# Expert weight streaming: paired ring buffers loaded by one DMA per matrix after the first quad, with a matching matmul order

A Trainium2 kernel in raw Bass, reviewed for correctness before it was run.

## The reference

~~~python
import math
import jax, jax.numpy as jnp
from jax import lax
import numpy as np
D_MODEL = 2048
BATCH = 1
SEQ = 256
DEPTH = 1
CHUNK = 64
D_MIX = D_MODEL
HEAD_DIM = 128
LRU_HEADS = 6
D_LRU = LRU_HEADS * HEAD_DIM
CONV_A = 4
LRU_C = 8.0
CONV_GROUPS = 4
D_CONV = CONV_GROUPS * HEAD_DIM
CONV_B = 3
SB_HEADS = 6
D_SB = SB_HEADS * HEAD_DIM
Q_BLOCK = 128
IN_SPLIT_SIZES = (D_LRU, D_LRU, D_CONV, D_CONV, D_CONV, D_SB, D_SB, D_SB)
D_IN = 2 * D_LRU + 3 * D_CONV + 3 * D_SB
N_GROUPS = 4
EXPERTS_PER_GROUP = 8
N_EXPERTS = N_GROUPS * EXPERTS_PER_GROUP
TOP_K = 2
D_EXPERT = 512
ROW_BLOCK = 128
EPS = 1e-6
kernel_name = 'hymba_style_rglru_shortconv_stickbreak_hiermoe'
def rmsnorm(x, g):
    xf = x.astype(jnp.float32)
    y = xf * lax.rsqrt(jnp.mean(xf * xf, axis=-1, keepdims=True) + EPS)
    return (y * g.astype(jnp.float32)).astype(x.dtype)
def causal_depthwise_conv(x, w):
    k = w.shape[0]
    return lax.conv_general_dilated(x, w[:, None, :].astype(x.dtype), window_strides=(1,),
                                    padding=[(k - 1, 0)],
                                    dimension_numbers=('NWC', 'WIO', 'NWC'),
                                    feature_group_count=x.shape[-1])
def _linear_combine(c1, c2):
    a1, b1 = c1
    a2, b2 = c2
    return a1 * a2, a2 * b1 + b2
def rg_lru(x, w_a, b_a, w_x, b_x, lam):
    bsz, s, _ = x.shape
    xf = x.astype(jnp.float32)
    xh = xf.reshape(bsz, s, LRU_HEADS, HEAD_DIM)
    r = jax.nn.sigmoid(jnp.einsum('bshi,hij->bshj', xh, w_a.astype(jnp.float32)).reshape(bsz, s, D_LRU)
                       + b_a.astype(jnp.float32))
    i = jax.nn.sigmoid(jnp.einsum('bshi,hij->bshj', xh, w_x.astype(jnp.float32)).reshape(bsz, s, D_LRU)
                       + b_x.astype(jnp.float32))
    log_a = -LRU_C * r * jax.nn.softplus(-lam.astype(jnp.float32))
    a = jnp.exp(log_a)
    u = jnp.sqrt(-jnp.expm1(2.0 * log_a)) * (i * xf)
    _, h = lax.associative_scan(_linear_combine, (a, u), axis=1)
    return h.astype(x.dtype)
def stick_breaking_attention(q, k, v):
    s_len = q.shape[2]
    scale = 1.0 / math.sqrt(HEAD_DIM)
    outs = []
    for blk in range(s_len // Q_BLOCK):
        start = blk * Q_BLOCK
        end = start + Q_BLOCK
        qb = q[:, :, start:end]
        kb = k[:, :, :end]
        vb = v[:, :, :end]
        z = jnp.einsum('bhqd,bhkd->bhqk', qb, kb) * scale
        t_pos = start + jnp.arange(Q_BLOCK)[:, None]
        s_pos = jnp.arange(end)[None, :]
        mask = s_pos < t_pos
        log_keep = jnp.where(mask, jax.nn.log_sigmoid(-z), 0.0)
        suffix = lax.cumsum(log_keep, axis=3, reverse=True) - log_keep
        w = jnp.where(mask, jnp.exp(jax.nn.log_sigmoid(z) + suffix), 0.0)
        outs.append(jnp.einsum('bhqk,bhkd->bhqd', w, vb))
    return jnp.concatenate(outs, axis=2)
def hierarchical_moe(h, w_rg, b_rg, w_re, b_re, w_gate, w_up, w_down):
    bsz, s, d = h.shape
    t = bsz * s
    xt = h.reshape(t, d)
    grp_logits = (xt @ w_rg).astype(jnp.float32) + b_rg.astype(jnp.float32)
    grp_prob = jax.nn.softmax(grp_logits, axis=-1)
    g_idx = jnp.argmax(grp_logits, axis=-1)
    p_g = jnp.take_along_axis(grp_prob, g_idx[:, None], axis=-1)[:, 0]
    exp_logits = ((xt @ w_re).astype(jnp.float32) + b_re.astype(jnp.float32)).reshape(t, N_GROUPS, EXPERTS_PER_GROUP)
    in_grp = jnp.take_along_axis(exp_logits, g_idx[:, None, None], axis=1)[:, 0]
    top_p, top_i = lax.top_k(jax.nn.softmax(in_grp, axis=-1), TOP_K)
    top_p = top_p / jnp.sum(top_p, axis=-1, keepdims=True)
    gates = p_g[:, None] * top_p
    expert_ids = g_idx[:, None] * EXPERTS_PER_GROUP + top_i
    tk = t * TOP_K
    flat_e = expert_ids.reshape(tk).astype(jnp.int32)
    flat_g = gates.reshape(tk)
    flat_tok = jnp.repeat(jnp.arange(t, dtype=jnp.int32), TOP_K)
    order = jnp.argsort(flat_e)
    e_sorted = flat_e[order]
    tok_sorted = flat_tok[order]
    g_sorted = flat_g[order]
    counts = jnp.zeros((N_EXPERTS,), jnp.int32).at[flat_e].add(1)
    padded = (counts + ROW_BLOCK - 1) // ROW_BLOCK * ROW_BLOCK
    starts = jnp.cumsum(counts) - counts
    pends = jnp.cumsum(padded)
    pstarts = pends - padded
    dest = pstarts[e_sorted] + (jnp.arange(tk, dtype=jnp.int32) - starts[e_sorted])
    n_blocks = -(-tk // ROW_BLOCK) + N_EXPERTS
    rows = n_blocks * ROW_BLOCK
    x_pad = jnp.zeros((rows, d), xt.dtype).at[dest].set(xt[tok_sorted])
    tok_pad = jnp.full((rows,), t, jnp.int32).at[dest].set(tok_sorted)
    gate_pad = jnp.zeros((rows,), jnp.float32).at[dest].set(g_sorted)
    block_start = jnp.arange(n_blocks, dtype=jnp.int32) * ROW_BLOCK
    block_expert = jnp.minimum(jnp.searchsorted(pends, block_start, side='right'), N_EXPERTS - 1)
    def expert_block(args):
        xb, e = args
        hid = jax.nn.silu(xb @ w_gate[e]) * (xb @ w_up[e])
        return hid @ w_down[e]
    y_pad = lax.map(expert_block, (x_pad.reshape(n_blocks, ROW_BLOCK, d), block_expert))
    y_pad = y_pad.reshape(rows, d) * gate_pad[:, None].astype(y_pad.dtype)
    out = jax.ops.segment_sum(y_pad, tok_pad, num_segments=t + 1)[:t]
    return out.reshape(bsz, s, d)
def setup_inputs(seed: int = 0) -> dict:
    key = jax.random.key(seed)
    ks = jax.random.split(key, 24)
    f32 = jnp.float32
    nrm = lambda k, shape, sc: jax.random.normal(k, shape, f32) * sc
    u = jax.random.uniform(ks[9], (DEPTH, D_LRU), f32, minval=0.9, maxval=0.999)
    sig = u ** (1.0 / LRU_C)
    lam = jnp.log(sig) - jnp.log1p(-sig)
    return {
        'x': jax.random.normal(ks[0], (BATCH, SEQ, D_MODEL), f32),
        'norm_mix': 1.0 + nrm(ks[1], (DEPTH, D_MODEL), 0.1),
        'w_in': nrm(ks[2], (DEPTH, D_MODEL, D_IN), D_MODEL ** -0.5),
        'conv_a_w': nrm(ks[3], (DEPTH, CONV_A, D_LRU), CONV_A ** -0.5),
        'conv_a_b': nrm(ks[4], (DEPTH, D_LRU), 0.02),
        'lru_wa': nrm(ks[5], (DEPTH, LRU_HEADS, HEAD_DIM, HEAD_DIM), HEAD_DIM ** -0.5),
        'lru_ba': nrm(ks[6], (DEPTH, D_LRU), 0.02),
        'lru_wx': nrm(ks[7], (DEPTH, LRU_HEADS, HEAD_DIM, HEAD_DIM), HEAD_DIM ** -0.5),
        'lru_bx': nrm(ks[8], (DEPTH, D_LRU), 0.02),
        'lru_lam': lam,
        'conv_b_w': nrm(ks[10], (DEPTH, CONV_B, D_CONV), CONV_B ** -0.5),
        'q_norm': 1.0 + nrm(ks[11], (DEPTH, HEAD_DIM), 0.1),
        'k_norm': 1.0 + nrm(ks[12], (DEPTH, HEAD_DIM), 0.1),
        'mix_norm': 1.0 + nrm(ks[13], (DEPTH, D_MIX), 0.1),
        'w_out': nrm(ks[14], (DEPTH, D_MIX, D_MODEL), D_MIX ** -0.5),
        'norm_ffn': 1.0 + nrm(ks[15], (DEPTH, D_MODEL), 0.1),
        'w_router_group': nrm(ks[16], (DEPTH, D_MODEL, N_GROUPS), D_MODEL ** -0.5),
        'b_router_group': nrm(ks[17], (DEPTH, N_GROUPS), 0.01),
        'w_router_expert': nrm(ks[18], (DEPTH, D_MODEL, N_EXPERTS), D_MODEL ** -0.5),
        'b_router_expert': nrm(ks[19], (DEPTH, N_EXPERTS), 0.01),
        'w_gate': nrm(ks[20], (DEPTH, N_EXPERTS, D_MODEL, D_EXPERT), D_MODEL ** -0.5),
        'w_up': nrm(ks[21], (DEPTH, N_EXPERTS, D_MODEL, D_EXPERT), D_MODEL ** -0.5),
        'w_down': nrm(ks[22], (DEPTH, N_EXPERTS, D_EXPERT, D_MODEL), D_EXPERT ** -0.5),
    }
def reference(x, norm_mix, w_in, conv_a_w, conv_a_b, lru_wa, lru_ba, lru_wx, lru_bx, lru_lam,
              conv_b_w, q_norm, k_norm, mix_norm, w_out, norm_ffn, w_router_group, b_router_group,
              w_router_expert, b_router_expert, w_gate, w_up, w_down):
    bsz, s, _ = x.shape
    split_idx = [int(c) for c in np.cumsum(IN_SPLIT_SIZES)[:-1]]
    for l in range(DEPTH):
        h = rmsnorm(x, norm_mix[l])
        proj = h @ w_in[l]
        xa, ga, bg, cg, xb, q, k, v = jnp.split(proj, split_idx, axis=-1)
        xa = causal_depthwise_conv(xa, conv_a_w[l]) + conv_a_b[l].astype(xa.dtype)
        ya = rg_lru(xa, lru_wa[l], lru_ba[l], lru_wx[l], lru_bx[l], lru_lam[l]) * jax.nn.gelu(ga)
        yb = bg * causal_depthwise_conv(cg * xb, conv_b_w[l])
        to_heads = lambda z: z.reshape(bsz, s, SB_HEADS, HEAD_DIM).transpose(0, 2, 1, 3).astype(jnp.float32)
        qh = to_heads(rmsnorm(q.reshape(bsz, s, SB_HEADS, HEAD_DIM), q_norm[l]))
        kh = to_heads(rmsnorm(k.reshape(bsz, s, SB_HEADS, HEAD_DIM), k_norm[l]))
        vh = to_heads(v)
        yc = stick_breaking_attention(qh, kh, vh).transpose(0, 2, 1, 3).reshape(bsz, s, D_SB).astype(x.dtype)
        y = jnp.concatenate([ya, yb, yc], axis=-1)
        y = rmsnorm(y.reshape(bsz, s, D_MIX // HEAD_DIM, HEAD_DIM), jnp.ones((HEAD_DIM,), jnp.float32))
        y = y.reshape(bsz, s, D_MIX) * mix_norm[l].astype(y.dtype)
        x = x + y @ w_out[l]
        h2 = rmsnorm(x, norm_ffn[l])
        x = x + hierarchical_moe(h2, w_router_group[l], b_router_group[l], w_router_expert[l],
                                 b_router_expert[l], w_gate[l], w_up[l], w_down[l])
    return x
_drawn_inputs = setup_inputs
def setup_inputs(seed=0):
    import zlib
    import numpy as np
    out = dict(_drawn_inputs(seed))
    spreads = {}
    factors = {'lru_ba': 8.0, 'lru_bx': 8.0, 'b_router_group': 8.0, 'b_router_expert': 4.225}
    for name, (base, spread) in spreads.items():
        noise = np.random.default_rng([zlib.crc32(name.encode()), seed]).standard_normal(out[name].shape)
        drawn = base * np.exp(spread * noise) if base else spread * noise
        out[name] = __import__('jax').numpy.asarray(drawn.astype(out[name].dtype))
    for name, factor in factors.items():
        out[name] = (out[name] * factor).astype(out[name].dtype)
    return out
~~~

## The kernel before

This version passed the check below.

Parts that the change does not touch are left out, as marked.

~~~python
from contextlib import ExitStack
import numpy as np
import concourse.bass as bass
from concourse import mybir
F32 = mybir.dt.float32
F32R = mybir.dt.float32r
BF16 = mybir.dt.bfloat16
I32 = mybir.dt.int32
ALU = mybir.AluOpType
ACT = mybir.ActivationFunctionType
AX = mybir.AxisListType.X
P = 128
EPS = 1e-6
MASKED = -1e30
LRU_C = 8.0
def hymba_layer(nc, x, norm_mix, w_in, conv_a_w, conv_a_b, lru_wa, lru_ba, lru_wx, lru_bx, lru_lam,
                conv_b_w, q_norm, k_norm, mix_norm, w_out, norm_ffn, w_router_group, b_router_group,
                w_router_expert, b_router_expert, w_gate, w_up, w_down, out):
    _, SEQ, D = x.shape
    TILES = SEQ // P
    KC = D // P
    CONV_A, D_LRU = conv_a_w.shape[1:]
    CONV_B, D_CONV = conv_b_w.shape[1:]
    HA, HB = D_LRU // P, D_CONV // P
    HC = (w_in.shape[2] - 2 * D_LRU - 3 * D_CONV) // 3 // P
    NG = w_router_group.shape[2]
    NE = w_router_expert.shape[2]
    EG = NE // NG
    F = w_gate.shape[3]
    FC = F // P
    assert (TILES, KC, FC, HA, HB, HC) == (2, 16, 4, 6, 4, 6)
    PW = 256
    PIECE = KC * PW * 4
    MIX_RING, MOE_RING = 4, 8
    BLK_XA, BLK_GA, BLK_BG = 0, HA, 2 * HA
    BLK_CG, BLK_XB = BLK_BG + HB, BLK_BG + 2 * HB
    BLK_Q = BLK_BG + 3 * HB
    BLK_K, BLK_V = BLK_Q + HC, BLK_Q + 2 * HC
# ... lines 39 to 42 left out
    N_IN = len(order)
    N_OUT = D // PW
    N_MIX = N_IN + N_OUT
    S_XA, S_V, S_GA, S_XB, S_CG, S_BG = 6, 9, 12, 15, 17, 19
    Y_ORDER = (3, 0, 1, 2)
    PARTS = 6
    SLOTS = 32
    QI = 4
    QUADS = NE // QI
    XQ = 4
    NX = XQ * QI
    NI = NE + NX + QI
    H = KC // 2
    DB = D // 4
    x_t = x[0].rearrange("(t p) d -> t p d", p=P)
    out_t = out[0].rearrange("(t p) d -> t p d", p=P)
    w_in_p = w_in[0].rearrange("(c p) n -> p c n", p=P)
    w_out_p = w_out[0].rearrange("(c p) n -> p c n", p=P)
    w_gate_p = w_gate[0].rearrange("e (p c) f -> e p c f", c=KC)
    w_up_p = w_up[0].rearrange("e (p c) f -> e p c f", c=KC)
    w_down_p = w_down[0].rearrange("e (p c) n -> e p c n", c=FC)
    with ExitStack() as ctx:
        def sem(name):
            return ctx.enter_context(nc.semaphore(name))
        base = 16512
        def at(name, shape, dt, offset):
            return nc.alloc_sbuf_tensor_at(name, [P] + shape, dt, offset=base + offset)
        o_proj = 6 * PIECE + TILES * D * 4 + 2 * KC * SEQ * 4
        w_split = at("w_split", [4, 4, 2, PW], F32R, 4 * PIECE)
        w_hi, w_lo = w_split[:, :, :, 0, :], w_split[:, :, :, 1, :]
        ring_at = [i * PIECE for i in range(6)] + [o_proj + 16 * SEQ * 4 + i * PIECE for i in range(2)]
        ring = [at(f"ring{i}", [KC * PW], F32, ring_at[i]) for i in range(MOE_RING)]
        o = 6 * PIECE
        x_acc = at("x_acc", [TILES, D], F32, o)
        conv_a = at("conv_a", [HA, SEQ], F32, o)
        lru_u = at("lru_u", [HA, SEQ], F32, o + HA * SEQ * 4)
        o += TILES * D * 4
        hT = at("hT", [KC, 2, SEQ], F32R, o)
        hT_hi, hT_lo = hT[:, :, 0, :], hT[:, :, 1, :]
        y_parts = at("y_parts", [KC, 2, SEQ], F32R, o)
        y_hi, y_lo = y_parts[:, :, 0, :], y_parts[:, :, 1, :]
        x_exp = at("x_exp", [KC, QI * SLOTS], F32, o)
        y_item = at("y_item", [2, DB], F32, o + 8192)
        give = at("give", [2, TILES, P], F32, o + 12288)
        o += KC * SEQ * 4
        gate_sb = at("gate_sb", [F], F32, o)
        up_sb = at("up_sb", [F], F32, o + 2048)
        silu_sb = at("silu_sb", [FC, SLOTS], F32, o + 4096)
        hidT = at("hidT", [FC, SLOTS], F32, o + 4608)
        pick = at("pick", [TILES, QI, SLOTS], F32, o + 5120)
        pick_gate = at("pick_gate", [TILES, QI, SLOTS], F32, o + 6144)
        rank_item = at("rank_item", [TILES, NI], F32, o + 8192)
        gate_item = at("gate_item", [TILES, NI], F32, o + 8704)
        small = at("small", [640], F32, o + 9216)
        logitsT = at("logitsT", [SEQ], F32, o + 12288)
        chosen = at("chosen", [TILES, QI, SLOTS], F32, o + 13312)
        o += KC * SEQ * 4
        h_tok = at("h_tok", [TILES, D], F32, o)
        squares_x = at("squares_x", [TILES, D], F32, o + TILES * D * 4)
        proj = at("proj", [BLK_V, SEQ], F32, o)
        x2_perm = at("x2_perm", [TILES, KC, P], F32, o)
        lru_w = at("lru_w", [2, HA, P], F32, o + BLK_BG * SEQ * 4)
        lru_a = at("lru_a", [HA, SEQ], F32, o + BLK_BG * SEQ * 4)
# ... lines 106 to 118 left out
        ones = at("ones", [P], F32, o + 512)
        w_rt = at("w_rt", [KC, NG + NE], F32, o + 1024)
        o += 1024 + KC * (NG + NE) * 4
        before = at("before", [P], BF16, o)
        ones_b = at("ones_b", [P], BF16, o + 256)
# ... lines 124 to 126 left out
        prm = at("prm", [96], F32, o + 1280)
        gain_ffn = at("gain_ffn", [KC], F32, o + 1664)
        b_rt = at("b_rt", [NG + NE], F32, o + 1728)
        desc = at("desc", [12], F32, o + 1888)
        iota_e = at("iota_e", [NX + QI + NE], F32, o + 1952)
        tab = at("tab", [2 + NX], I32, o + 2176)
        c_eps = at("c_eps", [1], F32, o + 2272)
        lru_c = at("lru_c", [HA], F32, o + 2304)
        lru_t = at("lru_t", [3, HA], F32, o + 2336)
        ssq = at("ssq", [TILES, 12], F32, o + 2432)
        sel_b = at("sel_b", [TILES, NE], BF16, o + 2528)
        squares = at("squares", [TILES, PW], F32, o + 2688)
        gain_mix = at("gain_mix", [KC], F32, o + 2688 + 2048)
        table_scratch = at("table_scratch", [8], F32, o + 2688 + 2112)
        assert base + o + 2688 + 2144 <= 229344
        scores = [scores0, scores1, scores2]
        R_CA, R_CAB = 0, CONV_A * HA
        R_BA, R_BX, R_LAM = R_CAB + HA, R_CAB + 2 * HA, R_CAB + 3 * HA
        R_CB = R_LAM + HA
        R_MIX = R_CB + CONV_B * HB
        R_Q, R_K = R_MIX + KC, R_MIX + KC + 1
        R_FFN = R_K + 1
        R_ALL = R_FFN + KC
# ... lines 150 to 157 left out
        PARS = 16 * len(prm_sources)
        ROUTER_PARS = 16 * 5
        banks = ctx.enter_context(nc.psum_tensor("banks", [P, 8, 512], F32))
        bank = [banks[:, i, :] for i in range(8)]
        AUX = 4
        HEAD_ACT = (D // 2, D // 2 + D // 8)
# ... lines 164 to 167 left out
        lru_in, x_again, out_done = sem("lru_in"), sem("x_again"), sem("out_done")
        piece_in = [sem(f"piece_in{i}") for i in range(MOE_RING)]
        consts_ready = sem("consts_ready")
        hi_ready, lo_ready = sem("hi_ready"), sem("lo_ready")
# ... lines 172 to 194 left out
        y_sq, y_norm, y_split = sem("y_sq"), sem("y_norm"), sem("y_split")
        y_hi_ready = sem("y_hi_ready")
        ssq2_ready = sem("ssq2_ready")
        x2_perm_ready = sem("x2_perm_ready")
        x2T_full, x2T_ready, x2T_used = sem("x2T_full"), sem("x2T_ready"), sem("x2T_used")
        logitsT_full, logitsT_ready = sem("logitsT_full"), sem("logitsT_ready")
        logits_full, e_ready, sub_ready = sem("logits_full"), sem("e_ready"), sem("sub_ready")
        sel_ready, rank_full = sem("sel_ready"), sem("rank_full")
        table_ready = sem("table_ready")
        piece_used = sem("piece_used")
        gate_folded, fold_full, further_done = sem("gate_folded"), sem("fold_full"), sem("further_done")
        gate_out, up_out = sem("gate_out"), sem("up_out")
        silu_ready, hid_ready = sem("silu_ready"), sem("hid_ready")
        y_out_act, y_out_dve = sem("y_out_act"), sem("y_out_dve")
        comb_full, acc_done = sem("comb_full"), sem("acc_done")
        gath_full, gath_out = sem("gath_full"), sem("gath_out")
        chosen_made, pick_ready, pick_gate_ready = sem("chosen_made"), sem("pick_ready"), sem("pick_gate_ready")
        give_full, give_ready = sem("give_full"), sem("give_ready")
        MOE_ORDER = [6, 7] + [(N_MIX + i) % MIX_RING for i in range(MIX_RING)] + [4, 5]
        MIX_USES = [len(range(i, N_MIX, MIX_RING)) for i in range(MIX_RING)] + [0] * 4
        PER_QUAD = PARTS * QI
        assert PER_QUAD % MOE_RING == 0
        def place_of(k, i):
            return MOE_ORDER[(PARTS * k + i) % MOE_RING]
        def piece_count(q, k, i):
            rounds = (PARTS * k + i) // MOE_RING + 1 + MIX_USES[place_of(k, i)]
            return q * (16 * PER_QUAD // MOE_RING) + 16 * rounds
        def half_place(q, k, part, h):
            return place_of(k, (part + 2 * h) if part < 2 else 4 + h)
        def half_landed(q, k, part, h):
            return piece_count(q, k, (part + 2 * h) if part < 2 else 4 + h)
        def half_order(q):
            return [(0, 0), (1, 0), (0, 1), (1, 1)]
        def piece_source(i, e):
            if i < 4:
                return (w_gate_p, w_up_p)[i % 2][e][:, (i // 2) * H:(i // 2 + 1) * H, :]
            return w_down_p[e][:, (i - 4) * (FC // 2):(i - 3) * (FC // 2), :]
        def first_quad(q):
            return isinstance(q, int) and q == 0
        def closing_quad(q):
            return isinstance(q, int) and q == QUADS - 1
        U_PRM = 0
        U_QK = 1
        U_Z = U_QK + HC
        U_LRU = U_Z + HC
        U_WT = U_LRU + HA
        U_PV = U_WT + HC
        U_YC = U_PV + HC // 2
        U_YA = U_YC + HC // 2
        U_YB = U_YA + HA // 2
        U_END = U_YB + HB // 2
        def aux(u):
            return bank[AUX + u % 4]
        def main_part(n):
            return banks[:, 2 * (n % 2):2 * (n % 2) + 2, 0:PW]
        def cross_part(n):
            return banks[:, 2 * (n % 2):2 * (n % 2) + 2, PW:2 * PW]
        def proj_place(n):
            if order[n] < BLK_V:
                return proj[:, order[n]:order[n] + 2, :]
            c0 = (order[n] - BLK_V) * P
            return v_tok[:, :, c0:c0 + PW]
        def y_block(c):
            return BLK_GA + c if c < HA + HB else BLK_Q + c - HA - HB
        Y_RUNS = {3: [(3, 12, 16)], 0: [(5, 0, 4)], 1: [(7, 4, 8)], 2: [(3, 10, 12), (8, 8, 10)]}
        block = ctx.enter_context(nc.Block())
        @block.sync
        def _(sp):
            for t in range(TILES):
                sp.dma_start(x_acc[:, t, :], x_t[t]).then_inc(x_in[t], 16)
            sp.dma_start(gain_rows[0:KC, :], norm_mix[0].rearrange("(c p) -> c p", p=P)).then_inc(gain_in, 16)
            def parameters():
                sp.wait_ge(consts_ready, 1)
                for r, src in prm_sources:
                    sp.dma_start(prm_rows[r:r + src.shape[0], :], src).then_inc(par_in, 16)
            def router_parameters():
# ... lines 271 to 273 left out
                sp.dma_start(b_rt[:, NG:], b_router_expert.to_broadcast([P, NE])).then_inc(router_in, 16)
                sp.dma_start(gain_ffn[:, :], norm_ffn[0].rearrange("(p c) -> p c", c=KC)).then_inc(router_in, 16)
                sp.wait_ge(hT_full, KC // 2)
                sp.dma_start(lru_w[:, 0], lru_wa[0].rearrange("h i j -> i h j")).then_inc(lru_in, 16)
                sp.dma_start(lru_w[:, 1], lru_wx[0].rearrange("h i j -> i h j")).then_inc(lru_in, 16)
            for n in range(N_MIX):
                if n >= MIX_RING:
                    sp.wait_ge(lo_ready, 4 * (n - MIX_RING) + 4)
                dst = ring[n % MIX_RING][:, :].rearrange("p (c n) -> p c n", c=KC)
                if n < N_IN:
                    src = w_in_p[:, :, order[n] * P:order[n] * P + PW]
                else:
                    src = w_out_p[:, :, (n - N_IN) * PW:(n - N_IN + 1) * PW]
                if n == 0:
                    for k in range(4):
                        sp.dma_start(dst[:, 4 * k:4 * k + 4, :], src[:, 4 * k:4 * k + 4, :]).then_inc(
                            head_w[k] if k < 3 else piece_in[0], 16)
                else:
                    sp.dma_start(dst, src).then_inc(piece_in[n % MIX_RING], 16)
                if n == 1:
                    parameters()
                if n == MIX_RING - 1:
                    router_parameters()
                if n == N_IN + 1:
                    sp.wait_ge(lru_out, 1)
                    for t in range(TILES):
                        sp.dma_start(x_acc[:, t, :], x_t[t]).then_inc(x_again, 16)
            def quad(q, n_extra=None):
                def item_pieces(k, e):
                    for i in range(PARTS):
                        m = PARTS * k + i
                        if first_quad(q) and m < 2:
                            sp.wait_ge(y_split, 4)
                        elif first_quad(q) and m < 6:
                            sp.wait_ge(lo_ready, 4 * (N_MIX - 6 + m) + 4)
                        elif first_quad(q) and m < 8:
                            sp.wait_ge(quarter_used, 4 * N_MIX)
                        else:
                            sp.wait_ge(piece_used, q * PER_QUAD + (m - MOE_RING + 1))
                        place = place_of(k, i)
                        src = piece_source(i, e)
                        sp.dma_start(ring[place][:, :].rearrange("p (c n) -> p c n", n=src.shape[2]),
                                     src).then_inc(piece_in[place], 16)
                for k in range(QI):
                    if n_extra is None:
                        item_pieces(k, q * QI + k)
                    else:
                        with sp.If(n_extra > (q - QUADS) * QI + k):
                            item_pieces(k, sp.value_load(tab[0:1, bass.ds((q - QUADS) * QI + (k + 2), 1)],
                                                         min_val=0, max_val=NE - 1))
            quad(0)
            with sp.Fori(1, QUADS - 1) as q:
                quad(q)
            quad(QUADS - 1)
            sp.wait_ge(table_ready, 1)
            n_extra = sp.value_load(tab[0:1, 0:1], min_val=0, max_val=NX - 1)
            with sp.If(n_extra > 0):
                with sp.Fori(QUADS, QUADS + XQ) as q:
                    with sp.If(n_extra > (q - QUADS) * QI):
                        quad(q, n_extra)
                sp.wait_ge(further_done, 1)
            for b in range(8):
                t, n = b // 4, b % 4
                sp.wait_ge(acc_done, (NE - 1) * 8 + (b + 1))
                sp.dma_start(out_t[t][:, n * DB:(n + 1) * DB], x_acc[:, t, n * DB:(n + 1) * DB]).then_inc(out_done, 16)
            sp.wait_ge(out_done, 16 * 8)
        @block.gpsimd
        def _(pool):
            steps = [0]
            def ordered(ins):
                steps[0] += 1
                ins.then_inc(pool_step, 1)
                pool.wait_ge(pool_step, steps[0])
            pool.memset(ident[:, :], 0.0)
            pool.memset(fold[:, :], 0.0)
            pool.memset(c_eps[:, :], EPS)
# ... lines 350 to 371 left out
            for t in range(TILES):
                pool.wait_ge(rstd1_ready, t + 1)
                for k in range(2, 4):
                    d = slice(k * D // 4, (k + 1) * D // 4)
                    pool.tensor_scalar(h_tok[:, t, d], x_acc[:, t, d], ssq[:, t, 2:3], None,
                                       ALU.mult).then_inc(h_late, 1)
            def square_blocks(dst, src, ready):
# ... lines 379 to 383 left out
            for b in range(HC // 2):
                z = scores[b][:, 0]
                pool.wait_ge(aux_free, U_Z + 2 * b + 2)
                for part in (z[:, :, 0:P], z[:, :, 2 * P:3 * P]):
                    ins = pool.affine_select(out=part, in_=part, compare_op=ALU.is_gt, fill=MASKED,
                                             base=0, pattern=[[0, 2], [-1, P]], channel_multiplier=1)
                ins.then_inc(z_masked, 1)
# ... lines 391 to 412 left out
            for k in range(N_OUT):
                pool.wait_ge(proj_free, N_IN + k + 1)
                rows = slice(k * PW // KC, (k + 1) * PW // KC)
                for t in range(TILES):
                    ins = pool.tensor_copy(x2_perm[:, t, :, rows].rearrange("p c k -> p k c"),
                                           x_acc[:, t, k * PW:(k + 1) * PW].rearrange("p (k c) -> p k c", c=KC))
                ins.then_inc(x2_perm_ready, 1)
        @block.scalar
        def _(act):
# ... lines 422 to 443 left out
            act.wait_ge(gain_full, 1)
            act.activation(gain_mix[:, :], bank[6][:, 0:KC], ACT.Copy).then_inc(gain_ready, 1)
            def hT_high(quarter):
                if quarter == 0:
# ... lines 448 to 460 left out
            def split_high(n, quarters=range(4)):
                if 0 in quarters and n > 0:
                    act.wait_ge(piece_in[n % MIX_RING], 16 * (n // MIX_RING + 1))
                for k in quarters:
                    g = 4 * n + k
                    if n == 0:
                        act.wait_ge(head_w[k] if k < 3 else piece_in[0], 16)
                    if g >= 4:
                        act.wait_ge(quarter_used, g - 3)
                    kk = k if n < N_IN else Y_ORDER[k]
                    src = ring[n % MIX_RING][:, kk * 4 * PW:(kk + 1) * 4 * PW].rearrange("p (c n) -> p c n", c=4)
                    act.activation(w_hi[:, k], src, ACT.Copy).then_inc(hi_ready, 1)
            def empty_projection(n):
# ... lines 474 to 512 left out
            def norm_log(uses, dst):
                for j, u in enumerate(uses):
                    act.wait_ge(aux_full, u + 1)
                    act.activation(dst[:, 2 * j:2 * j + 2, :], aux(u)[:, :].rearrange("p (h k) -> p h k", h=2),
# ... lines 517 to 529 left out
            def after_residual(k):
# ... lines 531 to 533 left out
                for t in range(TILES):
                    ins = act.activation(squares[:, t, :], x_acc[:, t, k * PW:(k + 1) * PW], ACT.Square,
                                         accum_out=ssq[:, t, 4 + k:5 + k])
                ins.then_inc(ssq2_ready, 1)
# ... lines 538 to 547 left out
            for n in range(N_MIX):
                if n == N_IN:
# ... lines 550 to 552 left out
                    split_high(n, range(3, 4))
                elif n == 0:
                    for k in range(4):
                        split_high(0, range(k, k + 1))
                        hT_high(k)
                else:
                    split_high(n)
                    if n == S_CG + 1:
# ... lines 561 to 634 left out
            def item_step(q, k):
                i = q * QI + k
                begins = first_quad(q) and k == 0
                act.wait_ge(piece_used, i * PARTS + half_order(q).index((0, 1)) + 1)
                if not begins:
                    act.wait_ge(fold_full, i)
# ... lines 641 to 649 left out
                act.activation(give[:, k % 2], b_fold[:, 2 * P:4 * P].rearrange("p (t s) -> p t s", t=TILES),
                               ACT.Copy).then_inc(give_ready, 1)
                act.wait_ge(piece_used, i * PARTS + 6)
                act.activation(y_item[0:P // 2, k % 2, :], b_down[0:P // 2, :], ACT.Copy).then_inc(y_out_act, 1)
            def quad(q, n_extra=None):
                for k in range(QI):
                    if n_extra is None:
# ... lines 657 to 671 left out
        def _(dve):
# ... lines 673 to 685 left out
            for t in range(TILES):
# ... lines 687 to 691 left out
                dve.wait_ge(ssq_ready, t + 1)
                dve.tensor_tensor(total, part[:, 0:1], part[:, 1:2], ALU.add).then_inc((head_sum, var_ready)[t], 1)
                dve.wait_ge((head_sum, var_ready)[t], 1)
                ordered(dve.tensor_scalar(var, total, 1.0 / D, EPS, ALU.mult, ALU.add))
# ... lines 696 to 701 left out
            for k in range(2):
                d = slice(k * D // 4, (k + 1) * D // 4)
                dve.tensor_scalar(h_tok[:, 1, d], x_acc[:, 1, d], ssq[:, 1, 2:3], None, ALU.mult).then_inc(h1_ready, 1)
            def hT_low(quarter):
                if quarter == 0:
# ... lines 707 to 880 left out
            TT = TILES
# ... lines 882 to 973 left out
            M = NX + QI
# ... lines 975 to 989 left out
            def fill_table():
# ... lines 991 to 994 left out
                for k in range(1, XQ):
                    ordered(dve.scalar_tensor_tensor(ntab[:, 1:2], ntab[:, 0:1], float(QI * k), ntab[:, 1:2],
                                                     ALU.is_gt, ALU.add))
                dve.tensor_copy(tab[:, :], ntab[:, 0:2 + NX]).then_inc(table_ready, 1)
            def rank_further_items(t):
                ordered(dve.tensor_tensor(cr, by_item, by_expert(excl), ALU.subtract))
# ... lines 1001 to 1007 left out
            def gather_out(q):
                for b in range(4):
                    dve.wait_ge(gath_full, q * 4 + (b + 1))
                    if not first_quad(q) and b == 0:
                        dve.wait_ge(piece_used, q * PER_QUAD - 2)
                    dve.tensor_tensor(x_exp[:, 4 * b:4 * b + 4, :],
                                      b_gath[b % 2][:, :].rearrange("p (c s) -> p c s", c=4),
# ... lines 1015 to 1021 left out
            def item_step(q, k, further_quad=False):
                i = q * QI + k
                begins = first_quad(q) and k == 0
                if not begins and not further_quad:
                    accumulate(i - 1, 0)
                    accumulate(i - 1, 1)
                dve.wait_ge(piece_used, i * PARTS + 4)
                if not begins:
                    dve.wait_ge(fold_full, i)
                dve.tensor_copy(up_sb[:, :], b_up[:, :]).then_inc(up_out, 1)
                dve.wait_ge(silu_ready, i + 1)
                if not begins:
                    dve.wait_ge(piece_used, i * PARTS)
                dve.wait_ge(fold_full, i + 1)
                dve.tensor_tensor(hidT[:, :, :], silu_sb[:, :, :],
                                  b_up_fold[:, 0:P].rearrange("p (f s) -> p f s", f=FC),
                                  ALU.mult).then_inc(hid_ready, 1)
                dve.wait_ge(piece_used, i * PARTS + 6)
                dve.tensor_copy(y_item[P // 2:P, k % 2, :], b_down[P // 2:P, :]).then_inc(y_out_dve, 1)
                if further_quad:
                    accumulate(i, 0)
                    accumulate(i, 1)
            def quad(q, n_extra=None):
                if n_extra is not None:
                    dve.wait_ge(give_full, q * QI)
# ... lines 1047 to 1051 left out
                for k in range(QI):
# ... lines 1053 to 1056 left out
                    else:
                        with dve.If(n_extra > (q - QUADS) * QI + k):
                            item_step(q, k, True)
                if n_extra is None and not closing_quad(q):
                    dve.wait_ge(give_full, (q + 1) * QI)
                    choose_gates(q + 1)
            quad(0)
            with dve.Fori(1, QUADS - 1) as q:
                quad(q)
            quad(QUADS - 1)
            accumulate(NE - 1, 0)
            accumulate(NE - 1, 1)
            n_extra = dve.value_load(tab[0:1, 0:1], min_val=0, max_val=NX - 1)
            with dve.If(n_extra > 0):
                with dve.Fori(QUADS, QUADS + XQ) as q:
                    with dve.If(n_extra > (q - QUADS) * QI):
                        quad(q, n_extra)
                dve.tensor_copy(hidT[:, 0, 0:1], silu_sb[:, 0, 0:1]).then_inc(further_done, 1)
        @block.tensor
        def _(pe):
# ... lines 1077 to 1081 left out
            pe.wait_ge(gain_in, 16)
            pe.transpose(bank[6][:, 0:KC], gain_rows[0:KC, :], ident[0:KC, 0:KC]).then_inc(gain_full, 1)
            def transpose_h(t, k):
                if k < 2:
                    pe.wait_ge((h0_ready, h1_ready)[t], k + 1)
                else:
                    pe.wait_ge(h_late, 2 * t + k - 1)
                for j in (2 * k, 2 * k + 1):
# ... lines 1090 to 1100 left out
            def piece(n, parity, kind):
                if not (isinstance(n, int) and n < 2):
                    pe.wait_ge(proj_free, n - 1)
                for k in range(4):
# ... lines 1105 to 1116 left out
                    for cc in range(4):
                        c = 4 * k + cc
                        for b in range(2):
                            dst = bank[2 * parity + b]
                            cols = slice(b * P, (b + 1) * P)
                            w_c, a_c = w_split[:, k, cc], (y_parts if kind == "y" else hT)[:, c]
                            stationary, moving = (w_c, a_c) if kind == "w" else (a_c, w_c)
                            pe.matmul(dst[:, 0:2 * PW], stationary[:, 0, cols], moving.rearrange("p s n -> p (s n)"),
                                      start=(k == 0 and cc == 0), stop=False)
                            ins = pe.matmul(dst[:, PW:2 * PW], stationary[:, 1, cols], moving[:, 0, :],
                                            start=False, stop=(k == 3 and cc == 3))
                    ins.then_inc(quarter_used, 1)
# ... lines 1129 to 1132 left out
            def use(u):
                if u >= 4:
                    pe.wait_ge(aux_free, u - 3)
                return aux(u)
            def sums(u, squares):
                for b in range(2):
# ... lines 1139 to 1213 left out
            NR = NG + NE
# ... lines 1215 to 1226 left out
            def logits(k):
                pe.wait_ge(x2T_ready, k + 1)
                for c in range(2):
                    ins = pe.matmul(logits_bank[0:NR, 0:SEQ], w_rt[:, 2 * k + c, :], x2T[:, k % 2, c, :],
                                    start=(k == 0 and c == 0), stop=(k == N_OUT - 1 and c == 1))
                ins.then_inc(x2T_used if k < N_OUT - 1 else logitsT_full, 1)
            pe.wait_ge(router_in, ROUTER_PARS)
            for k in range(N_OUT):
# ... lines 1235 to 1258 left out
            def combine(i, t, par):
                outputs_written(i + 1)
                pe.wait_ge(give_ready, i + 1)
                for n in range(4):
                    if t == 1:
                        pe.wait_ge(acc_done, i * 8 + n + 1)
                    elif not (isinstance(i, int) and i == 0):
                        pe.wait_ge(acc_done, i * 8 + n - 3)
                    rows = slice(SLOTS * n, SLOTS * (n + 1))
                    pe.matmul(b_comb[n][:, :], give[rows, par, t, :], y_item[rows, par, :],
                              start=True, stop=True).then_inc(comb_full, 1)
            def gather(q, blocks=range(4), further_quad=False):
                if first_quad(q):
                    pe.wait_ge(x2_perm_ready, N_OUT)
                pe.wait_ge(pick_ready, q + 1)
                if not first_quad(q):
                    pe.wait_ge(acc_done, (q * QI - (0 if further_quad else 1)) * 8)
                for b in blocks:
                    if not (first_quad(q) and b < 2):
                        pe.wait_ge(gath_out, q * 4 + (b - 1))
                    for c in range(4):
                        for t in range(TILES):
                            ins = pe.matmul(b_gath[b % 2][:, c * P:(c + 1) * P], x2_perm[:, t, 4 * b + c, :],
                                            pick[:, t].rearrange("p i s -> p (i s)"), start=(t == 0), stop=(t == 1))
                    ins.then_inc(gath_full, 1)
            def item_step(q, k, further_quad=False):
                i = q * QI + k
                begins = first_quad(q) and k == 0
                ends = closing_quad(q) and k == QI - 1
                defers = not begins and not further_quad
                cols = slice(SLOTS * k, SLOTS * (k + 1))
                def fold_part(part, to):
                    for f in range(FC):
                        ins = pe.matmul(to[:, f * SLOTS:(f + 1) * SLOTS],
                                        part[:, :].rearrange("p (k f) -> p f k", f=FC)[:, f, :], fold[:, :],
                                        start=True, stop=True)
                    return ins
                for step, (part, h) in enumerate(half_order(q)):
                    if begins and step == 2:
                        gather(q, range(2, 4))
                    weights = ring[half_place(q, k, part, h)]
                    pe.wait_ge(piece_in[half_place(q, k, part, h)], half_landed(q, k, part, h))
                    dst = (b_gate, b_up)[part]
                    if h == 0 and not begins:
                        pe.wait_ge((gate_out, up_out)[part], i)
                    for cc in range(H):
                        c = h * H + cc
                        j = c % 4
                        if k == 0 and part == 0 and j == 0:
                            pe.wait_ge(gath_out, q * 4 + (c // 4 + 1))
                        ins = pe.matmul(dst[SLOTS * j:SLOTS * (j + 1), :], x_exp[:, c, cols],
                                        weights[:, cc * F:(cc + 1) * F], start=(c < 4), stop=(c >= KC - 4))
                    ins.then_inc(piece_used, 1)
                    if step == 0 and defers:
                        if k == 0:
                            pe.wait_ge(gath_out, q * 4 + 4)
                        combine(i - 1, 0, (k - 1) % 2)
                    if step == 2 and defers:
                        combine(i - 1, 1, (k - 1) % 2)
                    if (part, h) == (0, 1):
                        pe.wait_ge(pick_gate_ready, q + 1)
                        if not begins:
                            pe.wait_ge(hid_ready, i)
                            pe.wait_ge(give_ready, i)
                        for t in range(TILES):
                            for n in range(4):
                                ins = pe.matmul(b_fold[SLOTS * n:SLOTS * (n + 1), (2 + t) * P:(3 + t) * P],
                                                pick_gate[:, t, k, :], ident[:, :], start=True, stop=True)
                        ins.then_inc(give_full, 1)
                        pe.wait_ge(gate_out, i + 1)
                        fold_part(gate_sb, b_fold).then_inc(gate_folded, 1)
                pe.wait_ge(up_out, i + 1)
                if defers:
                    pe.wait_ge(acc_done, i * 8 - 3)
                elif further_quad:
                    pe.wait_ge(acc_done, i * 8)
                if k == 0:
                    pe.wait_ge(gath_out, q * 4 + 4)
                fold_part(up_sb, b_up_fold).then_inc(fold_full, 1)
                if ends:
                    keep_clock(b_up, 3)
                pe.wait_ge(hid_ready, i + 1)
                if not begins:
                    outputs_written(i)
                for h in range(2):
                    weights = ring[half_place(q, k, 2, h)]
                    if ends and h == 1:
                        keep_clock(b_up, 6)
                    pe.wait_ge(piece_in[half_place(q, k, 2, h)], half_landed(q, k, 2, h))
                    for ff in range(FC // 2):
                        f = h * (FC // 2) + ff
                        for n in range(4):
                            ins = pe.matmul(b_down[SLOTS * n:SLOTS * (n + 1), :], hidT[:, f, :],
                                            weights[:, ff * D + n * DB:ff * D + (n + 1) * DB],
                                            start=(f == 0), stop=(f == FC - 1))
                    ins.then_inc(piece_used, 1)
                if further_quad:
                    combine(i, 0, k % 2)
                    combine(i, 1, k % 2)
            def quad(q, n_extra=None):
                if first_quad(q):
                    gather(q, range(2))
                else:
                    gather(q, further_quad=n_extra is not None)
                for k in range(QI):
                    if n_extra is None:
                        item_step(q, k)
                    else:
                        with pe.If(n_extra > (q - QUADS) * QI + k):
                            item_step(q, k, True)
            quad(0)
            with pe.Fori(1, QUADS - 1) as q:
                quad(q)
            quad(QUADS - 1)
            combine(NE - 1, 0, 1)
            combine(NE - 1, 1, 1)
            pe.wait_ge(table_ready, 1)
            n_extra = pe.value_load(tab[0:1, 0:1], min_val=0, max_val=NX - 1)
            with pe.If(n_extra > 0):
                with pe.Fori(QUADS, QUADS + XQ) as q:
                    with pe.If(n_extra > (q - QUADS) * QI):
                        quad(q, n_extra)
_INS = ['x', 'norm_mix', 'w_in', 'conv_a_w', 'conv_a_b', 'lru_wa', 'lru_ba', 'lru_wx', 'lru_bx', 'lru_lam',
        'conv_b_w', 'q_norm', 'k_norm', 'mix_norm', 'w_out', 'norm_ffn', 'w_router_group', 'b_router_group',
        'w_router_expert', 'b_router_expert', 'w_gate', 'w_up', 'w_down']
def kernel(**inputs):
# ... lines 1385 to 1388 left out
    for name in _INS:
        a = np.ascontiguousarray(inputs[name])
        arrays[f"in_{name}"] = a
        args.append(nc.dram_tensor(f"in_{name}", a.shape, mybir.dt.from_np(a.dtype), kind="ExternalInput").ap())
    args.append(nc.dram_tensor("out_0", inputs["x"].shape, F32, kind="ExternalOutput").ap())
    hymba_layer(nc, *args)
    r = _run(nc, [arrays], core_ids=[0])
    return r.results[0]["out_0"]
~~~

## The change

After the first quad of experts, each expert matrix (gate, up, down) is fetched by one 4 MiB DMA into a pair of adjacent ring buffers instead of by two 2 MiB DMAs, which halves the DMA count and lengthens each contiguous run. The ring addresses are rotated so that every pair in `MOE_ORDER` is contiguous, and four `twin` tensors are laid over the pairs. The tensor engine then takes both halves of gate before both halves of up, and waits once per pair. The last down matrix of the closing quad stays as two DMAs so that its first half can be multiplied while its second half is still landing.

~~~diff
--- before.py
+++ after.py
@@ -69,10 +69,11 @@
             return nc.alloc_sbuf_tensor_at(name, [P] + shape, dt, offset=base + offset)
         o_proj = 6 * PIECE + TILES * D * 4 + 2 * KC * SEQ * 4
         w_split = at("w_split", [4, 4, 2, PW], F32R, 4 * PIECE)
         w_hi, w_lo = w_split[:, :, :, 0, :], w_split[:, :, :, 1, :]
-        ring_at = [i * PIECE for i in range(6)] + [o_proj + 16 * SEQ * 4 + i * PIECE for i in range(2)]
+        ring_at = [(i - 1) % MIX_RING * PIECE for i in range(MIX_RING)] + [i * PIECE for i in (4, 5)] + [o_proj + 16 * SEQ * 4 + i * PIECE for i in range(2)]
         ring = [at(f"ring{i}", [KC * PW], F32, ring_at[i]) for i in range(MOE_RING)]
+        twin = [at(f"twin{j}", [2 * KC * PW], F32, ring_at[i]) for j, i in enumerate((6, 1, 3, 4))]
         o = 6 * PIECE
         x_acc = at("x_acc", [TILES, D], F32, o)
         conv_a = at("conv_a", [HA, SEQ], F32, o)
         lru_u = at("lru_u", [HA, SEQ], F32, o + HA * SEQ * 4)
@@ -218,14 +219,23 @@
             return MOE_ORDER[(PARTS * k + i) % MOE_RING]
         def piece_count(q, k, i):
             rounds = (PARTS * k + i) // MOE_RING + 1 + MIX_USES[place_of(k, i)]
             return q * (16 * PER_QUAD // MOE_RING) + 16 * rounds
+        def twin_of(k, part):
+            return (3 * k + part) % (MOE_RING // 2)
         def half_place(q, k, part, h):
-            return place_of(k, (part + 2 * h) if part < 2 else 4 + h)
+            if first_quad(q):
+                return place_of(k, (part + 2 * h) if part < 2 else 4 + h)
+            return MOE_ORDER[2 * twin_of(k, part) + h]
         def half_landed(q, k, part, h):
-            return piece_count(q, k, (part + 2 * h) if part < 2 else 4 + h)
+            if first_quad(q):
+                return piece_count(q, k, (part + 2 * h) if part < 2 else 4 + h)
+            return q * (16 * PER_QUAD // MOE_RING) + 16 * ((3 * k + part) // (MOE_RING // 2) + 1
+                                                           + MIX_USES[half_place(q, k, part, h)])
+        def apart(q, k, part):
+            return closing_quad(q) and k == QI - 1 and part == 2
         def half_order(q):
-            return [(0, 0), (1, 0), (0, 1), (1, 1)]
+            return [(0, 0), (1, 0), (0, 1), (1, 1)] if first_quad(q) else [(0, 0), (0, 1), (1, 0), (1, 1)]
         def piece_source(i, e):
             if i < 4:
                 return (w_gate_p, w_up_p)[i % 2][e][:, (i // 2) * H:(i // 2 + 1) * H, :]
             return w_down_p[e][:, (i - 4) * (FC // 2):(i - 3) * (FC // 2), :]
@@ -313,14 +323,29 @@
                         place = place_of(k, i)
                         src = piece_source(i, e)
                         sp.dma_start(ring[place][:, :].rearrange("p (c n) -> p c n", n=src.shape[2]),
                                      src).then_inc(piece_in[place], 16)
+                def item_twins(k, e):
+                    for part, whole in enumerate((w_gate_p, w_up_p, w_down_p)):
+                        j = twin_of(k, part)
+                        width = F if part < 2 else D
+                        sp.wait_ge(piece_used, q * PER_QUAD + 2 * (3 * k + part) - 6)
+                        if apart(q, k, part):
+                            for h in range(2):
+                                place = MOE_ORDER[2 * j + h]
+                                sp.dma_start(ring[place][:, :].rearrange("p (c n) -> p c n", n=width),
+                                             piece_source(4 + h, e)).then_inc(piece_in[place], 16)
+                        else:
+                            sp.dma_start(twin[j][:, :].rearrange("p (c n) -> p c n", n=width),
+                                         whole[e]).then_inc(piece_in[MOE_ORDER[2 * j]], 16)
                 for k in range(QI):
-                    if n_extra is None:
+                    if first_quad(q):
                         item_pieces(k, q * QI + k)
+                    elif n_extra is None:
+                        item_twins(k, q * QI + k)
                     else:
                         with sp.If(n_extra > (q - QUADS) * QI + k):
-                            item_pieces(k, sp.value_load(tab[0:1, bass.ds((q - QUADS) * QI + (k + 2), 1)],
+                            item_twins(k, sp.value_load(tab[0:1, bass.ds((q - QUADS) * QI + (k + 2), 1)],
                                                          min_val=0, max_val=NE - 1))
             quad(0)
             with sp.Fori(1, QUADS - 1) as q:
                 quad(q)
@@ -1296,9 +1321,10 @@
                 for step, (part, h) in enumerate(half_order(q)):
                     if begins and step == 2:
                         gather(q, range(2, 4))
                     weights = ring[half_place(q, k, part, h)]
-                    pe.wait_ge(piece_in[half_place(q, k, part, h)], half_landed(q, k, part, h))
+                    if first_quad(q) or h == 0:
+                        pe.wait_ge(piece_in[half_place(q, k, part, h)], half_landed(q, k, part, h))
                     dst = (b_gate, b_up)[part]
                     if h == 0 and not begins:
                         pe.wait_ge((gate_out, up_out)[part], i)
                     for cc in range(H):
@@ -1343,9 +1369,10 @@
                 for h in range(2):
                     weights = ring[half_place(q, k, 2, h)]
                     if ends and h == 1:
                         keep_clock(b_up, 6)
-                    pe.wait_ge(piece_in[half_place(q, k, 2, h)], half_landed(q, k, 2, h))
+                    if first_quad(q) or apart(q, k, 2) or h == 0:
+                        pe.wait_ge(piece_in[half_place(q, k, 2, h)], half_landed(q, k, 2, h))
                     for ff in range(FC // 2):
                         f = h * (FC // 2) + ff
                         for n in range(4):
                             ins = pe.matmul(b_down[SLOTS * n:SLOTS * (n + 1), :], hidT[:, f, :],
~~~

## The check

The check is the build for the chip, then a run in the instruction-level simulator with its race detector on. The run must end, and the outputs must be finite and agree with the reference within bounds. The ways it can end:

A. it passes
B. a data race: two accesses to the same memory (SBUF, PSUM or DRAM) that nothing orders, a PSUM bank conflict among them
C. a semaphore race: a wait that different increments can meet, or an increment or clear that is not ordered with a wait and can change what the wait sees
D. deadlock or hang: instructions wait on each other for ever, whether the build finds the cycle, the simulator stops, or the run times out
E. NaN or inf turns up in an output or on the way
F. wrong values: finite, but they differ from the reference by more than the check allows
G. a read of memory that was never written or still holds another tile's data, or an access out of bounds
H. the build refuses the kernel: no space, an operand or instruction that the hardware rules do not allow, or a check of the builder such as low-precision accumulation
I. the chip stops the program with an error

## The review, before the run

**Layout.** `N_MIX` is 21 + 8 = 29, so `MOE_ORDER` is [6, 7, 1, 2, 3, 0, 4, 5]. The new `ring_at` puts ring1, 2, 3, 0 at 0, 1, 2, 3 × `PIECE`. The pairs (6,7), (1,2), (3,0) and (4,5) are therefore each contiguous and in order, and the `twin` bases 6, 1, 3, 4 match them. The mixer phase addresses rings by index, so permuting the four addresses is harmless there. Rings 4 and 5 still lie over `w_split`, guarded by `quarter_used`.

**Shapes.** A twin holds 8192 floats. Gate and up are 16 × 512 and down is 4 × 2048, and both fit exactly. Half h starts at `c = 8h` (gate, up) or `c = 2h` (down), as the matmuls index it.

**Reuse of a slot in flight.** Let T = 12q + 3k + part. The previous user of the slot is T−4, which is finished at `piece_used` = 2T−6. That is the wait `q * PER_QUAD + 2 * (3 * k + part) - 6`. At the hand-over from quad 0, T = 12 waits for 18, which covers pieces 16 and 17 on rings 6 and 7. T = 15 waits for 24, which covers pieces 22 and 23. This is safe.

**New matmul order.** `half_order` becomes gate, gate, up, up.
- ScalarE's wait uses `.index((0, 1)) + 1`, so it follows to +2.
- VectorE's `i * PARTS + 4` still means that all of up is done.
- `combine(i - 1, 1, ...)` moves after the gate fold. That fold needs `gate_out`, `hid_ready` and `give_ready`, and nothing visible makes these depend on the later accumulate.
- The `acc_done` wait before `fold_part(up_sb, b_up_fold)` still follows both combines. No cycle shows here.

**Landing counts, first of each pair.** A whole-twin DMA does `.then_inc(piece_in[MOE_ORDER[2 * j]], 16)`. Each slot is used three times per quad, which gives 48 per quad, plus 16 × `MIX_USES`. For ring 4 at the last down matrix, the wait is 7·48 + 16·3 = 384. The increments are 48 (quad 0) + 6·48 + 48 = 384. This matches.

**Landing counts, second of each pair.** This place deserves the least trust. Twin DMAs never touch `piece_in[MOE_ORDER[2 * j + 1]]`. For ordinary items that is harmless, because tensor-engine waits are skipped for h = 1 and the one semaphore covers both halves. The exception is `apart(q, k, part)`, which is true for q = 7, k = 3, part = 2. There 3k + part = 11, so j = 3 and the rings are 4 and 5. The sync engine issues two DMAs, the second incrementing `piece_in[5]` by 16. The tensor engine then waits for h = 1 through `if first_quad(q) or apart(q, k, 2) or h == 0`.

The threshold from `half_landed(7, 3, 2, 1)` is 7·48 + 16·(11 // 4 + 1 + 0) = 384. `piece_in[5]` has received:
- 48 in quad 0, from pieces 7, 15 and 23;
- nothing in quads 1 to 6;
- nothing from T = 87 and T = 91, the earlier slot-3 twins of quad 7;
- 16 from the apart DMA.

The total is 64. `half_landed` computes the second half as if that ring had gained 48 per quad, and h changes only the `MIX_USES` term, which is 0 for ring 5.

No other visible increment can make up the difference. The mixer uses only rings 0 to 3. Further-quad twins increment only first-of-pair semaphores, and the tensor engine never reaches them.

The tensor engine therefore stops before the second half of expert 31's down product, with `piece_used` at 191. ScalarE and VectorE wait for 31·6 + 6 = 192. The sync engine waits on `acc_done` before the stores, or, with further items, on `piece_used` in a further quad or on `further_done`. Nothing moves again.

**Anything earlier.** Ordinary twin reads are ordered by the first-half wait, and overwrites by `piece_used`. No earlier race or build refusal is visible. Numerics are unchanged, because each bank still accumulates its chunks in the same order.

A 2%, B 2%, C 1%, D 92%, E 0.5%, F 0.5%, G 0.5%, H 1%, I 0.5%

Forecast: D

## The result

The version read memory that it had not written, or went out of bounds.

~~~text
RuntimeError: Attempt to read data for sbuf tensor ring6_56 (id: 13) accessed memory that's potentially conflicting with
  - twin0_58 (line 69, 
~~~

## The repair

A later version passed the same check. Against the failing version:

~~~diff
--- before.py
+++ after.py
@@ -223,22 +223,28 @@
         def twin_of(k, part):
             return (3 * k + part) % (MOE_RING // 2)
         def half_place(q, k, part, h):
             if first_quad(q):
                 return place_of(k, (part + 2 * h) if part < 2 else 4 + h)
             return MOE_ORDER[2 * twin_of(k, part) + h]
         def half_landed(q, k, part, h):
             if first_quad(q):
                 return piece_count(q, k, (part + 2 * h) if part < 2 else 4 + h)
+            if h == 1:
+                return 16 * (PER_QUAD // MOE_RING + 1 + MIX_USES[half_place(q, k, part, h)])
             return q * (16 * PER_QUAD // MOE_RING) + 16 * ((3 * k + part) // (MOE_RING // 2) + 1
                                                            + MIX_USES[half_place(q, k, part, h)])
         def apart(q, k, part):
             return closing_quad(q) and k == QI - 1 and part == 2
+        def half_of(q, k, part, h):
+            if first_quad(q) or apart(q, k, part):
+                return ring[half_place(q, k, part, h)][:, :]
+            return twin[twin_of(k, part)][:, h * KC * PW:(h + 1) * KC * PW]
         def half_order(q):
             return [(0, 0), (1, 0), (0, 1), (1, 1)] if first_quad(q) else [(0, 0), (0, 1), (1, 0), (1, 1)]
         def piece_source(i, e):
             if i < 4:
                 return (w_gate_p, w_up_p)[i % 2][e][:, (i // 2) * H:(i // 2 + 1) * H, :]
             return w_down_p[e][:, (i - 4) * (FC // 2):(i - 3) * (FC // 2), :]
         def first_quad(q):
             return isinstance(q, int) and q == 0
         def closing_quad(q):
@@ -1315,19 +1321,19 @@
                 def fold_part(part, to):
                     for f in range(FC):
                         ins = pe.matmul(to[:, f * SLOTS:(f + 1) * SLOTS],
                                         part[:, :].rearrange("p (k f) -> p f k", f=FC)[:, f, :], fold[:, :],
                                         start=True, stop=True)
                     return ins
                 for step, (part, h) in enumerate(half_order(q)):
                     if begins and step == 2:
                         gather(q, range(2, 4))
-                    weights = ring[half_place(q, k, part, h)]
+                    weights = half_of(q, k, part, h)
                     if first_quad(q) or h == 0:
                         pe.wait_ge(piece_in[half_place(q, k, part, h)], half_landed(q, k, part, h))
                     dst = (b_gate, b_up)[part]
                     if h == 0 and not begins:
                         pe.wait_ge((gate_out, up_out)[part], i)
                     for cc in range(H):
                         c = h * H + cc
                         j = c % 4
                         if k == 0 and part == 0 and j == 0:
@@ -1361,19 +1367,19 @@
                 if k == 0:
                     pe.wait_ge(gath_out, q * 4 + 4)
                 fold_part(up_sb, b_up_fold).then_inc(fold_full, 1)
                 if ends:
                     keep_clock(b_up, 3)
                 pe.wait_ge(hid_ready, i + 1)
                 if not begins:
                     outputs_written(i)
                 for h in range(2):
-                    weights = ring[half_place(q, k, 2, h)]
+                    weights = half_of(q, k, 2, h)
                     if ends and h == 1:
                         keep_clock(b_up, 6)
                     if first_quad(q) or apart(q, k, 2) or h == 0:
                         pe.wait_ge(piece_in[half_place(q, k, 2, h)], half_landed(q, k, 2, h))
                     for ff in range(FC // 2):
                         f = h * (FC // 2) + ff
                         for n in range(4):
                             ins = pe.matmul(b_down[SLOTS * n:SLOTS * (n + 1), :], hidT[:, f, :],
                                             weights[:, ff * D + n * DB:ff * D + (n + 1) * DB],
~~~

## Which parts matter

Each of these was run through the same check:

- only the part of the repair at lines 232 to 232 (from `return q * (16 * PER_QUAD // MOE_RING) + 16 * ((3 * k + part) // (MOE_`) of the failing version: read memory that it had not written, or went out of bounds, as before
- only the part of the repair at lines 236 to 236 (from `def half_order(q):`) of the failing version: read memory that it had not written, or went out of bounds, as before
- the repair without its part at lines 232 to 232 (from `return q * (16 * PER_QUAD // MOE_RING) + 16 * ((3 * k + part) // (MOE_`) of the failing version: deadlocked ("DeadlockException: Deadlock detected! / simulate(): machine quiescent with 47 timeline(s) still parked — deadlock: /   core 0 I-1414: parked on SemWait { wait: SyncWait { sync_type: semaphore, id: 180, ant_name: Some("piece_used"), wait_mode: sem_ge_imm, wait_value: Some(192), wait_reg: None }, receive_overhead_ns: 8 }")
- the repair without its part at lines 1324 to 1324 (from `weights = ring[half_place(q, k, part, h)]`) of the failing version: read memory that it had not written, or went out of bounds, as before
- the repair without its part at lines 1370 to 1370 (from `weights = ring[half_place(q, k, 2, h)]`) of the failing version: read memory that it had not written, or went out of bounds, as before

## Why

**The fault.** After quad 0, the weights are written under one tensor name and read under another. The sync engine loads an ordinary matrix with `sp.dma_start(twin[j][:, :].rearrange("p (c n) -> p c n", n=width), whole[e])`. The tensor engine still reads it with `weights = ring[half_place(q, k, part, h)]` for gate and up, and with `weights = ring[half_place(q, k, 2, h)]` for down.

The two names cover the same bytes: `twin0` is placed at `ring_at[6]`, and ring 7 follows one `PIECE` later. The tool, however, tracks the tensor that a read names.

**How the message arises.** In quad 0 each piece is loaded and read through `ring`, so the names agree. The first twin load is q = 1, k = 0, part = 0. There `twin_of` gives 0, the DMA writes `twin[0]`, and the sync engine has waited for `piece_used` ≥ 24 − 6 = 18. Pieces 0 to 17 are then consumed, including 16 and 17, the last quad-0 users of rings 6 and 7.

The tensor engine's first matmul group of that item reads `ring[MOE_ORDER[0]]`, which is ring 6. Its bytes now belong to `twin0`. That matches "sbuf tensor ring6_56" conflicting with "twin0_58", and the quoted line 69 is the allocation in `at`. The trip is counted from the code; the message names none.

Overlap alone is not refused. The earlier version also overlaid `ring` on other tensors and passed. The repair keeps both overlapping names and passes. What the message reports is a read through one name of bytes that, by the code, were last written through another.

**What removes it.** `half_of` returns the matching half of `twin[twin_of(k, part)]` for twin loads, and `ring` for quad 0 and for the `apart` matrix, which are loaded through `ring`. Both call sites are needed. Without the change at line 1324 (gate and up), or without the one at line 1370 (down), the same kind of failure remains. Adding only the definition of `half_of` at line 236 changes nothing, because nothing calls it.

The slice `h * KC * PW:(h + 1) * KC * PW` selects exactly the bytes that the ring name selected. This part therefore gives the checker consistent names and does not move or reorder any data.

**A second fault behind it.** The `if h == 1` return in `half_landed` has nothing to do with the message. Applied alone it leaves the failure as before, while the repair without it deadlocks on `piece_used` ≥ 192.

Twin loads increment only the first semaphore of each pair. By the `apart` matrix (q = 7, k = 3, part = 2), `piece_in[5]` has received 48 in quad 0 and 16 from the second `apart` DMA, 64 in all. The failing version waits for 7·48 + 16·3 = 384.

In code order, the tensor engine's wait on `piece_in` stands before the second half of the down matmuls. Their `ins.then_inc(piece_used, 1)` is the 31·6 + 6 = 192nd increment. A wait for `piece_used` ≥ 192 can be met only by that increment, so the parked wait depends on the tensor engine, which waits for a count that no DMA will supply. The repair's 16·(3 + 1 + 0) = 64 is a real cure. The fault stayed hidden because the read in quad 1 stops the run long before quad 7.

**Not settled.** The message is cut after "line 69, ", so it may have listed more tensors. The exact ownership rule, the engine of I-1414, and the failing read in the two runs that lacked one call site are not shown.

## On a chip

The name mismatch alone should do no harm on a chip: by the addresses in `ring_at` both names select the same bytes, and the first-half wait on `piece_in` orders the read after the load. The hidden landing count would hang a chip too, since 64 never reaches 384; this rests on the code and on the deadlocked run, with no chip run shown.

## The review in hindsight

The review forecast D and gave G 0.5%. Its landing-count arithmetic was right: the run without the `half_landed` repair deadlocked on `piece_used` ≥ 192, just as it worked out, and the repair's 64 is its 64. That fault lay behind an earlier one.

The step that fell short is "Ordinary twin reads are ordered by the first-half wait, and overwrites by `piece_used`. No earlier race or build refusal is visible." The review had shown that each twin starts at the right address and that its halves are indexed correctly. Both quoted sentences hold as written, but the search covered only races and build refusals: it took equal addresses and correct ordering as enough, without asking under which tensor name each access is made.

Setting the two printed lines side by side would have shown the mismatch: the DMA writes `twin[j]`, the matmul reads `ring[half_place(q, k, part, h)]`. In quad 0 the weights are written and read through one name, `ring`, so for them this mix was new. It occurs from the first item of quad 1, far ahead of the last item of quad 7, where the review placed the stop.

## What to carry to other kernels

When a change lays a second tensor over an existing buffer, pair every write with its reads by tensor name as well as by address; the simulator here refused a `ring` read of bytes loaded through `twin`, although the bytes were the same. Change every reader along with the writer, since leaving either call site on the old name still failed. When one DMA replaces two, recount each semaphore that lost its increments, including for the special case that still waits on it. A fault found late in the program does not rule out another one earlier, so continue the search back to the first trip that the change touches.
